# A change to a kernel

A Trainium2 kernel in Tile. Each change is traced through the code before it is run; then its result is given, and at the end why.

## The inputs

From the reference program:

~~~python
D_MODEL = 1024
BATCH = 1
SEQ = 512
DEPTH = 1
CHUNK = 64
N_META = 16
META_PAD = CHUNK - N_META
Q_BLOCK = 128
FOX_HEADS = 8
FOX_HEAD_DIM = 64
FOX_WIDTH = FOX_HEADS * FOX_HEAD_DIM
GDN_HEADS = 8
GDN_HEAD_DIM = 64
GDN_WIDTH = GDN_HEADS * GDN_HEAD_DIM
GDN_CONV = 4
D_FF = 2816
FFN_CONV = 3
IN_SPLITS = (3 * FOX_WIDTH, FOX_HEADS, 3 * GDN_WIDTH, GDN_WIDTH, GDN_HEADS, GDN_HEADS, 2 * D_MODEL)
IN_WIDTH = 3 * FOX_WIDTH + FOX_HEADS + 4 * GDN_WIDTH + 2 * GDN_HEADS + 2 * D_MODEL
RMS_EPS = 1e-6
NEG_INF = -1e30
kernel_name = "hybrid_fox_gdn_convffn_meta"
_first_inputs = setup_inputs
_narrow_inputs = setup_inputs
~~~

The reference program's inputs, by name, type and shape:

~~~text
x: float32 [1, 512, 1024]
meta_tokens: float32 [16, 1024]
w_in: float32 [1, 1024, 5656]
fgt_bias: float32 [1, 8]
gdn_conv_w: float32 [1, 4, 1536]
gdn_a_log: float32 [1, 8]
gdn_dt_bias: float32 [1, 8]
gdn_norm_w: float32 [1, 64]
gate_bias: float32 [1, 2048]
w_branch_fox: float32 [1, 512, 1024]
w_branch_gdn: float32 [1, 512, 1024]
w_out: float32 [1, 1024, 1024]
norm_mix_w: float32 [1, 1024]
norm_ffn_w: float32 [1, 1024]
ffn_w_up: float32 [1, 1024, 5632]
ffn_conv_w: float32 [1, 3, 5632]
ffn_conv_b: float32 [1, 5632]
ffn_w_down: float32 [1, 2816, 1024]
norm_final_w: float32 [1024]
~~~

## The kernel

This version passes the check below. Parts that the changes do not touch are left out, as marked.

~~~python
import math
from contextlib import ExitStack, nullcontext
import numpy as np
import concourse.bass as bass
import concourse.tile as tile
from concourse import mybir
from concourse._compat import with_exitstack
from concourse.bass_isa import ReduceOp
from concourse.masks import make_identity
F32 = mybir.dt.float32
F32R = mybir.dt.float32r
I32 = mybir.dt.int32
# ... lines 13 to 17 left out
P = 128
D = 1024
KT = D // P
T = 528
NM = 16
OFF = 14
TO = T - OFF
# ... lines 25 to 27 left out
NCH = 9
C = 64
TP = NCH * C
EPS = 1e-6
GATES = list(range(8, 16)) + list(range(8))
TMPB = {'y': 2, 'cv': 2, 'th': 1, 'sq': 1}
SZB = 2
SOLVEP = 300
BF_A = 3
BFM = (0, 1, 3)
BPARTS = 1
INORDER = ()
W0K = 2
CC_AT = 1
N_WARM = 8
LAG = 0
X_AHEAD = 1
XPRIO = 1000
CSTQ = 1
# ... lines 47 to 53 stand in the diff
SOON_W = 200
SOON_E = 200
SOON_B = 100
F2B = 4
# ... lines 58 to 78 stand in the diff
        if dbg is not None:
            dbg(nc, name, ap)
    keep = ctx.enter_context(tc.tile_pool(name="keep", bufs=1))
    wraw = ctx.enter_context(tc.tile_pool(name="wraw", bufs=3))
    whi = ctx.enter_context(tc.tile_pool(name="whi", bufs=2))
    wlo = ctx.enter_context(tc.tile_pool(name="wlo", bufs=2))
    dram = ctx.enter_context(tc.tile_pool(name="dram", bufs=1, space=DRAM))
    mmp = ctx.enter_context(tc.tile_pool(name="mmp", bufs=3, space=PSUM))
    cst = keep.tile([P, C_N], F32, name="cst")
    prm = keep.tile([P, PG_N], F32, name="prm")
    ident = keep.tile([P, P], F32, name="ident")
    ones = keep.tile([P, P], F32, name="ones")
    epsb = keep.tile([P, 2], F32, name="epsb")
    dve.memset(ones, 1.0)
    dve.memset(epsb[:, 0:1], EPS)
    dve.memset(epsb[:, 1:2], 64.0 * EPS)
    make_identity(nc, ident)
    warm = mmp.tile([P, 512], F32, tag="mm", name="ps_warm")
    for i in range(N_WARM):
        pe.matmul(warm[:, 0:P], ident, ident, start=True, stop=True)
    def weights(src, k, name, eng=None, parts=1, cut=True):
        n = k * P
        raw = wraw.tile([P, 8 * P], F32, tag="raw", name=f"raw_{name}")
        hi = whi.tile([P, 8 * P], F32R, tag="hi", name=f"hi_{name}")
        lo = wlo.tile([P, 8 * P], F32R, tag="lo", name=f"lo_{name}")
        step = n // parts
# ... lines 105 to 107 left out
        with tc.high_priority(offset=SOON_W):
            for a in range(0, n, step):
                act.activation(hi[:, a:a + step], raw[:, a:a + step], AF.Copy)
                (eng or dve).tensor_tensor(lo[:, a:a + step], raw[:, a:a + step], hi[:, a:a + step].bitcast(F32), op=ALU.subtract)
        return hi, lo
    def product(ps, wh, wl, xh, xl, k0, k, a, b, first=True, last=True, w0=0):
        for i in range(k):
            ws = slice((w0 + i) * P, (w0 + i + 1) * P)
            pe.matmul(ps, wh[:, ws], xh[:, k0 + i, a:b], start=first and i == 0, stop=False)
            pe.matmul(ps, wh[:, ws], xl[:, k0 + i, a:b], start=False, stop=False)
            pe.matmul(ps, wl[:, ws], xh[:, k0 + i, a:b], start=False, stop=last and i == k - 1)
# ... lines 119 to 123 left out
    def norm_scale(pl, y, parts, n):
        v = pl.tile([P, n], F32, tag="nv", bufs=1, name="nv")
        t = pl.tile([P, n], F32, tag="nt", bufs=1, name="nt")
        for ps, a, b in parts:
            act.activation(y[:, a:b], ps, AF.Ln, scale=1.0 / D, bias=epsb[:, 0:1])
            dve.tensor_scalar(v[:, a:b], ps, 1.0 / D, EPS, op0=ALU.mult, op1=ALU.add)
        act.activation(y, y, AF.Exp, scale=-0.5)
        dve.tensor_tensor(t, y, y, op=ALU.mult)
        dve.scalar_tensor_tensor(t, t, -0.5, v, op0=ALU.mult, op1=ALU.mult)
        dve.scalar_tensor_tensor(y, t, 1.5, y, op0=ALU.add, op1=ALU.mult)
    ld = dram.tile([NCH, 4, P, C], F32, name="ld")
# ... lines 135 to 140 left out
    qd = dram.tile([12, P, T], F32, name="qd")
# ... lines 142 to 145 left out
    def bank(tag, name):
        return gps.tile([P, 512], F32, tag=tag, name=name, bufs=2 if tag == "a" else 3)
# ... lines 148 to 150 left out
    xh = projp.tile([P, KT, T], F32R, name="xh")
    xl = projp.tile([P, KT, T], F32R, name="xl")
    rstd = projp.tile([P, T], F32, name="rstd")
    rstdh = projp.tile([P, T], F32, name="rstdh")
    HALF = ((0, 264), (264, T))
    HALFO = ((OFF, OFF + 258), (OFF + 258, T))
    early = [(0, p) for p in range(4)] + [(1, g) for g in GATES[:N_EARLY]]
    early[X_AT:X_AT] = [(2, j) for j in range(3, 3 + N_FOX)]
    order, rest = list(range(9)), [(13, 17, 33)[kind] + i for kind, i in early]
    for step in PLAN.split():
# ... lines 161 to 166 left out
    for p in range(4):
        order += [33 + j for j in range(max(3 * p, 3 + N_FOX), 3 * p + 3)]
        order += [late_gates.pop(0) for _ in range(min(LATE[p], len(late_gates)))]
    order += late_gates
    ready, begun = {}, {}
    def w_in_tile(i):
        ready[i] = weights(w_in[i].rearrange("p k c -> p (k c)"), KT, f"in{i}", dve)
    def begin(i, halves, banks="mm"):
# ... lines 175 to 179 left out
        for h, (a, b) in enumerate(halves):
            tag = banks if isinstance(banks, str) else banks[h]
            ps = mmp.tile([P, 512], F32, tag="mm", name=f"ps_in{i}") if tag == "mm" else bank(tag, f"ps_in{i}")
# ... lines 183 to 194 left out
    with tc.tile_pool(name="inp", bufs=1) as inp:
        xr = inp.tile([P, KT, T], F32, name="xr")
        nc.scalar.dma_start(prm, par)
        w01, raw01 = [], []
        for i in range(2):
            raw01.append(wraw.tile([P, 8 * P], F32, tag="raw", name=f"raw_in{i}"))
            w01.append((inp.tile([P, 8 * P], F32R, name="hi_in0"), inp.tile([P, 8 * P], F32R, name="lo_in0")) if i == 0 else
                       (whi.tile([P, 8 * P], F32R, tag="hi", name="hi_in1"), wlo.tile([P, 8 * P], F32R, tag="lo", name="lo_in1")))
# ... lines 203 to 212 left out
        for k in range(KT):
            g = prm[:, PG_MIX + k:PG_MIX + k + 1]
            with tc.high_priority(offset=XPRIO):
                act.activation(xh[:, k, :], xr[:, k, :], AF.Copy, scale=g)
                if k in w01_at:
                    for i in range(2):
                        hi, lo = w01[i]
                        act.activation(hi[:, w01_at[k]], raw01[i][:, w01_at[k]], AF.Copy)
                dve.scalar_tensor_tensor(xl[:, k, :], xr[:, k, :], g, xh[:, k, :].bitcast(F32), op0=ALU.mult, op1=ALU.subtract)
                if k in w01_at:
                    for i in range(2):
                        hi, lo = w01[i]
# ... lines 225 to 240 left out
        parts = []
# ... lines 242 to 267 left out
        act.activation(gt, gt, AF.Tanh, bias=gbh[:, i:i + 1])
# ... lines 269 to 289 left out
    def fox_tiles(pl, pairs):
# ... lines 291 to 293 left out
        for h2 in range(2):
# ... lines 295 to 297 left out
        pool.tensor_copy(vh[:, :, 1, :], ones[:, 0:1].unsqueeze(2).broadcast_to([P, 5, C]))
# ... lines 299 to 304 left out
    def fox_q(p):
# ... lines 306 to 314 left out
        for h2 in range(2):
            r, q = slice(h2 * C, (h2 + 1) * C), slice((1 - h2) * C, (2 - h2) * C)
            act.activation(QH[r, h2, :], qf[r, 2:TO], AF.Copy)
            act.activation(QH[q, h2, :], qf[r, 2:TO], AF.Copy)
            dve.tensor_tensor(QL[r, h2, :], qf[r, 2:TO], QH[r, h2, :].bitcast(F32), op=ALU.subtract)
    def fox_k(p):
# ... lines 321 to 324 left out
        if 0 < p and 3 * p + 1 < 3 + N_FOX:
            nc.sync.dma_start(kf[:, 0:T], qd[3 * p + 1, :, 0:T])
# ... lines 327 to 329 left out
        for h2 in range(2):
            r, q = slice(h2 * C, (h2 + 1) * C), slice((1 - h2) * C, (2 - h2) * C)
            act.activation(KS[r, h2, 0:T], kf[r], AF.Copy)
            dve.tensor_tensor(KS[q, h2, 0:T], kf[r], KS[r, h2, 0:T].bitcast(F32), op=ALU.subtract)
    def fox_v(p):
        vf = fox.tmp(f"vf{p}")
        VH, VL = fox.vh[p], fox.vl[p]
        def evac(ps, a, b):
            dve.tensor_tensor(vf[:, a:b], ps, rstd[:, a:b], op=ALU.mult)
        if 0 < p and 3 * p + 2 < 3 + N_FOX:
            nc.sync.dma_start(vf[:, 0:T], qd[3 * p + 2, :, 0:T])
        else:
            project(35 + 3 * p, HALF, evac)
        pv = fox.bank("ps_fv")
        pw = fox.bank("ps_fw")
        for j in range(4):
            pe.transpose(pv[:, j * P:(j + 1) * P], vf[:, j * P:(j + 1) * P], ident)
        pe.transpose(pw[0:NM, 0:P], vf[:, SEQ:T], ident)
        act.activation(fox.vt[p], pv[0:NM, 0:P], AF.Copy)
        for ps, js, n in ((pv, slice(0, 4), P), (pw, slice(4, 5), NM)):
            src = ps[0:n, 0:(js.stop - js.start) * P].rearrange("p (j a c) -> p j a c", a=2, c=C)
            hi, lo = VH[0:n, js, 0:3:2, :], VL[0:n, js, 0:3:2, :]
            act.activation(hi, src, AF.Copy)
            dve.tensor_tensor(lo, src, hi.bitcast(F32), op=ALU.subtract)
    def fox_scores(p, h2):
# ... lines 355 to 357 left out
        for j, (c0, n, m0, dw, so, po) in enumerate(KTL):
            np_ = P if j < 4 else NM
            ps = fox.bank("ps_s")
            ks = slice(j * P, j * P + np_)
            pe.matmul(ps[0:np_, m0:], ks_[:, h2, ks], qh[:, h2, m0:], start=True, stop=False)
            pe.matmul(ps[0:np_, m0:], ks_[:, h2, ks], ql[:, h2, m0:], start=False, stop=True)
            nb = negc[0:np_, j, h:h + 1]
            mask = cst[0:np_, C_M0:C_M0 + dw] if j == 0 else cst[0:np_, C_M1:C_M1 + dw]
            dve.scalar_tensor_tensor(s[0:np_, so:so + dw], ps[0:np_, c0:c0 + dw], nb, mask,
                                     op0=ALU.add, op1=ALU.add)
            if n > dw:
                act.activation(s[0:np_, so + dw:so + n], ps[0:np_, c0 + dw:], AF.Identity, bias=nb)
            if j == 1:
                if MXC:
                    act.activation(mx[:, 0:c0], s[:, 0:c0], AF.Copy)
# ... lines 373 to 379 left out
        for j, (c0, n, m0, dw, so, po) in enumerate(KTL):
            np_ = P if j < 4 else NM
            dve.tensor_tensor(s[0:np_, so:so + n], s[0:np_, so:so + n], mb[0:np_, c0:], op=ALU.subtract)
        act.activation(s[:, 0:1328], s[:, 0:1328], AF.Exp, scale=0.5)
        act.activation(s[0:NM, 1328:], s[0:NM, 1328:], AF.Exp, scale=0.5)
        return s
    def fox_values(p, h2, s, den):
        VH, VL, PH, PL = fox.vh[p], fox.vl[p], PHb[h2], PLb[h2]
        r, q = slice(h2 * C, (h2 + 1) * C), slice((1 - h2) * C, (2 - h2) * C)
        for np_, a, b, po in ((P, 0, 1184, 0), (P, 1184, 1328, 1296), (NM, 1328, NS, 1440)):
            hi, lo = PH[0:np_, po:po + b - a], PL[0:np_, po:po + b - a]
            act.activation(hi, s[0:np_, a:b], AF.Copy)
            dve.tensor_tensor(lo, s[0:np_, a:b], hi.bitcast(F32), op=ALU.subtract)
        o = fps.tile([P, 512], F32, tag="o", bufs=2, name="ps_fo")
        vs = slice(h2, h2 + 2)
        for j, (c0, n, m0, dw, so, po) in enumerate(KTL):
            pr = slice(po - (c0 - m0), po + n)
            for t, (v, w) in enumerate(((VH, PH), (VH, PL), (VL, PH))):
                pe.matmul(o[:, m0:], v[:, j, vs, :].rearrange("p a c -> p (a c)"), w[:, pr],
                          start=j == 0 and t == 0, stop=j == 4 and t == 2)
        n = 1 if p < 3 else C
        act.activation(den[r.start:r.start + n], o[q.start:q.start + n], AF.Copy)
        act.activation(ofT[r, p, 2:], o[r], AF.Copy)
    with ExitStack() as gctx:
        gp = gctx.enter_context(tc.tile_pool(name="gp", bufs=1))
        subp = proj_ctx.enter_context(tc.tile_pool(name="sp", bufs=1, side="right"))
        ep_ctx = ExitStack()
        ep = ep_ctx.enter_context(tc.tile_pool(name="ep", bufs=1, side="right"))
        def tmp(tag, name):
            return ep.tile([P, T], F32, tag=tag, name=name, bufs=TMPB[tag])
        def main(ap):
            return ap.rearrange("p (n c) -> p n c", c=C)
        hmE = ep.tile([104, P], F32R, name="hmE")
        pool.memset(hmE.bitcast(F32), 0.0)
        dve.tensor_copy(hmE[0:40].rearrange("p (a b) -> p a b", b=C),
# ... lines 415 to 423 stand in the diff
        R1, R2, KB, AB = [], [], [], ep.tile([104, 2, TP], F32R, name="AB")
        def chunk_constants():
            for i in range(2):
                r1 = ep.tile([104, 4, 2, C], F32R, name=f"r1_{i}")
                pool.tensor_tensor(r1, cst[0:104, C_R1:C_R1 + 128].rearrange("p (b c) -> p b c", b=2).unsqueeze(1).broadcast_to([104, 4, 2, C]),
                                   cst[0:104, C_PM:C_PM + 4].unsqueeze(2).unsqueeze(3).broadcast_to([104, 4, 2, C]), op=ALU.mult)
                R1.append(r1)
                r2 = ep.tile([104, 2, C], F32R, name=f"r2_{i}")
                pool.tensor_tensor(r2, cst[0:104, C_R2:C_R2 + C].unsqueeze(1).broadcast_to([104, 2, C]),
                                   cst[0:104, C_HM2:C_HM2 + 2].unsqueeze(2).broadcast_to([104, 2, C]), op=ALU.mult)
                R2.append(r2)
                kb = ep.tile([P, 4, P], F32, name=f"kb_{i}")
# ... lines 436 to 442 stand in the diff
        def evac_small(ps, a, b):
            t = VB.rearrange("p a b c -> p (a b c)")[:, 512 + a:512 + b]
            dve.tensor_tensor(t[0:72, :b - a], ps[0:72, :], rstd[0:72, a:b], op=ALU.mult)
            sc, bi = cst[0:72, C_SG:C_SG + 1], sbs
            if a == 0:
                act.activation(xs[:, 0:NM], t[0:72, 0:NM], AF.Identity, scale=sc, bias=bi)
                act.activation(xs[:, P:P + 248], t[0:72, NM:264], AF.Identity, scale=sc, bias=bi)
            else:
                act.activation(xs[:, P + 248:], t[0:72, :264], AF.Identity, scale=sc, bias=bi)
        project(0, HALF, evac_small)
        W = 5 * 24
        ps = bank("a", "ps_t")
        for j in range(5):
            pe.transpose(ps[:, j * 72:(j + 1) * 72], xs[:, j * P:(j + 1) * P], ident[0:72, 0:72])
        sx, sp, se, s2, sr = (og[:, 640 + i * W:640 + (i + 1) * W] for i in range(5))
        sx, sp = (t.rearrange("p (a b) -> p a b", b=24) for t in (sx, sp))
        for g in range(3):
            dve.tensor_copy(sx[:, :, g * 8:(g + 1) * 8],
                            ps[:, 0:360].rearrange("p (j g) -> p j g", g=72)[:, :, g * 32:g * 32 + 8])
        sxf = sx.rearrange("p a b -> p (a b)")
        act.activation(se, sxf, AF.Abs)
        act.activation(se, se, AF.Exp, scale=-1.0)
        dve.tensor_scalar(s2, se, 2.0, None, op0=ALU.add)
        dve.reciprocal(s2, s2)
        dve.tensor_tensor(se, se, s2, op=ALU.mult)
        dve.tensor_tensor(s2, se, se, op=ALU.mult)
        dve.tensor_scalar(sr, s2, 1.0 / 17, None, op0=ALU.mult)
        for m in (15, 13, 11, 9, 7, 5, 3):
            dve.scalar_tensor_tensor(sr, sr, 1.0 / m, s2, op0=ALU.add, op1=ALU.mult)
        dve.tensor_scalar(s2, se, 2.0, None, op0=ALU.mult)
# ... lines 473 to 506 stand in the diff
        CUT = NM + 256
        def gdn_tile(kind, pair, ss=None):
            idx = kind * 4 + pair
            y = tmp("y", f"y{idx}")
            def evac(ps, a, b):
                dve.tensor_tensor(y[:, a:b], ps, rstdh[:, a:b], op=ALU.mult)
            project(1 + idx, HALF, evac)
            cw = prm[:, PG_GC + 4 * idx:PG_GC + 4 * idx + 4]
            a = tmp("cv", f"cv{idx}")
            act.activation(a, y[:, 0:T], AF.Copy, scale=cw[:, 3:4])
            for j in range(1, 4):
                dve.scalar_tensor_tensor(a[:, j:], y[:, 0:T - j], cw[:, 3 - j:4 - j], a[:, j:],
                                         op0=ALU.mult, op1=ALU.add)
            th = tmp("th", f"th{idx}")
            act.activation(th, a, AF.Tanh)
            if kind == 2:
                dve.scalar_tensor_tensor(a, th, 1.0, a, op0=ALU.add, op1=ALU.mult)
                return a
            d0, d1 = kq[:, pair, kind, 0, 0:NM], kq[:, pair, kind, 1:, :]
            dve.scalar_tensor_tensor(d0, th[:, 0:NM], 1.0, a[:, 0:NM], op0=ALU.add, op1=ALU.mult)
            dve.scalar_tensor_tensor(d1, main(th[:, NM:]), 1.0, main(a[:, NM:]), op0=ALU.add, op1=ALU.mult)
            sq = tmp("sq", f"sq{idx}")
            sqh, sql = (subp.tile([P, 1024], F32R, tag=t, name=n)[:, 0:T] for t, n in (("LS", f"sqh{idx}"), ("X", f"sql{idx}")))
            for t in (sqh, sq):
                act.activation(t[:, 0:NM], d0, AF.Square)
                act.activation(main(t[:, NM:T]), d1, AF.Square)
            dve.tensor_tensor(sql, sq, sqh.bitcast(F32), op=ALU.subtract)
            sel = selR[:, pair * 8:pair * 8 + 8]
            for i, t in enumerate((sqh, sql)):
                first, last = pair == 0 and i == 0, pair == 3 and i == 1
                pe.matmul(ss[0][0:8, 0:CUT], sel, t[:, 0:CUT], start=first, stop=last)
# ... lines 538 to 544 stand in the diff
                    t0 = NM + i * P if w == P else 0
                    pe.transpose(pv[0:w, i * P:(i + 1) * P], v[:, t0:t0 + w], ident)
                for i in range(2 if w == P else 1):
                    ns, r, w2 = slice(1 + i, NCH, 2) if w == P else slice(0, 1), slice(i * C, i * C + min(w, C)), min(w, C)
# ... lines 549 to 596 stand in the diff
            r1, r2, kb = R1[n % 2], R2[n % 2], KB[n % 2]
            for p in range(4):
                act.activation(r1[0:40, p], AB[0:40, :, cols].bitcast(F32), AF.Copy, scale=cst[0:40, C_PM + p:C_PM + p + 1])
            for h2 in range(2):
                act.activation(r2[64:104, h2], AB[64:104, 0, cols].bitcast(F32), AF.Copy, scale=cst[64:104, C_HM2 + h2:C_HM2 + h2 + 1])
            for h2 in range(2):
                rows = slice(h2 * C, (h2 + 1) * C)
                act.activation(kb[rows, :, rows], kq[rows, :, 0, n, :], AF.Copy)
            r1f = r1.rearrange("p a b c -> p (a b c)")
            pd = bank("a", "ps_d")
            pe.matmul(pd, r2.rearrange("p a b -> p (a b)"), r1f, start=True, stop=True)
            dx = ep.tile([P, 512], F32, tag="dx", bufs=2, name="dx")
            act.activation(dx, pd, AF.Exp)
            pa = bank("b", "ps_e")
            pe.matmul(pa, hmE, r1f, start=True, stop=True)
            ex = ep.tile([P, 512], F32, tag="ex", bufs=2, name="ex")
            act.activation(ex, pa, AF.Exp)
            pk = bank("b", "ps_kk")
            for p in range(4):
                pe.matmul(pk[:, p * P:(p + 1) * P], kb[:, p, :], kq[:, p, :, n, :],
                          start=True, stop=True)
            dve.tensor_tensor(LA[:, n].rearrange("p a b c -> p (a b c)"), pk, dx, op=ALU.mult)
            if n % 2 == 0 and n < NCH - 1:
                pt = bank("a", "ps_kt")
                for p in range(4):
                    pe.transpose(pt[:, p * P:(p + 1) * P], kq[:, p, 0, n:n + 2, :].rearrange("p a b -> p (a b)"), ident)
# ... lines 623 to 630 stand in the diff
            dve.tensor_tensor(kqn, kqn, ex.rearrange("p (a b c) -> p a b c", a=4, b=2), op=ALU.mult)
        LA2 = LA.rearrange("p n q w c -> p (n q) w c")
        def solve(L, Y, m, sub):
            np_ = L.shape[0]
            pool.memset(Y, 0.0)
            pool.memset(Y.rearrange("p a b -> p (a b)")[:, 0::m + 1], 1.0)
            for j in range(m - 1):
                w = m - 1 - j
                t = sub()[0:np_, 0:(j + 1) * w].rearrange("p (a b) -> p a b", b=w)
                dve.tensor_tensor(t, L[:, j, j + 1:].unsqueeze(1).broadcast_to([np_, j + 1, w]),
                                  Y[:, 0:j + 1, j:j + 1].broadcast_to([np_, j + 1, w]), op=ALU.mult)
                dve.tensor_tensor(Y[:, 0:j + 1, j + 1:], Y[:, 0:j + 1, j + 1:], t, op=ALU.subtract)
        def solve_meta():
            L0, X0 = (subp.tile([P, 1024], F32, tag=t, name=n)[0:8, 0:256].rearrange("p (a b) -> p a b", b=16)
                      for t, n in (("LS", "L0"), ("X", "X0")))
# ... lines 646 to 649 left out
            for h2 in range(2):
                nc.sync.dma_start(LA[h2 * C:h2 * C + 16, 0, :, 0, 0:16],
                                  x0d[h2 * 4:h2 * 4 + 4].rearrange("m s c -> s m c"))
        TZ = gp.tile([P, 32, 32], F32, name="TZ")
        def solve_blocks(_):
            LS, X = (subp.tile([P, 1024], F32, tag=n, name=n).rearrange("p (a b) -> p a b", b=32) for n in ("LS", "X"))
# ... lines 656 to 658 left out
            with tc.high_priority(offset=SOLVEP):
                solve(LS, X, 32, lambda: subp.tile([P, 256], F32, tag="sub", name="sub"))
                act.activation(LS[0:C], X[0:C].rearrange("p s c -> p c s"), AF.Copy)
            nc.sync.dma_start(td, LS[0:C])
            nc.sync.dma_start(xd, X)
# ... lines 664 to 669 left out
        def join_blocks(g):
            ms = range(g * 16, g * 16 + 16)
            pz = bank("a", "ps_z3")
# ... lines 673 to 676 left out
            for r in range(0, P, C):
                act.activation(TZ[r + 32:r + C, ms.start:ms.stop], pz[r + 32:r + C].rearrange("p (a b) -> p a b", b=32),
                               AF.Copy, scale=-1.0)
            pz = bank("a", "ps_z4")
# ... lines 681 to 684 left out
            for r in range(0, P, C):
                act.activation(LA2[r:r + 32, 4 + ms.start:4 + ms.stop, 0, 32:],
                               pz[r:r + 32].rearrange("p (a b) -> p a b", b=32), AF.Copy)
        S = gp.tile([P, 4, C], F32, name="S")
        ssn_, rsn_, rsv_ = (gp.tile([P, 3, 3, 4], F32, name=n) for n in ("ssn", "rsn", "rsv"))
        rst_ = gp.tile([P, 3, 3, 4], F32, name="rst")
        ON = []
        def heads(ps, o, lhsT, rhs, pairs, start=True, stop=True):
            for p in pairs:
                for h2 in range(2):
                    rows = slice(h2 * C, (h2 + 1) * C)
                    pe.matmul(ps[rows, o + p * C:o + (p + 1) * C], lhsT(rows, p), rhs[rows, p, :],
                              start=start is True or start == p, stop=stop, skip_group_check=start is not True)
        def chunk_step(n):
            p1, p2 = bank("b", "ps_1"), bank("b", "ps_2")
            kt = KTn[n] if n < NCH - 1 else None
            vn = gp.tile([P, 4, C], F32, tag="vn", bufs=2, name="vn")
            scd = r = None
            if n:
                r = gp.tile([P, 4, C], F32, tag="r", bufs=2, name="r")
                if n < NCH - 1:
                    scd = gp.tile([P, 4, C], F32, tag="scd", bufs=2, name="scd")
                    dve.tensor_tensor(scd, S, cd[:, :, n:n + 1].broadcast_to([P, 4, C]), op=ALU.mult)
            with tc.high_priority(offset=URGENT):
                for g in range(0, 4, GRP):
                    pairs, ps, pc = range(g, g + GRP), slice(g, g + GRP), slice(g * C, (g + GRP) * C)
                    if n:
                        heads(p1, 0, lambda rows, p: kq[rows, p, 0, n, :], S, pairs)
                        dve.tensor_tensor(r[:, ps], VB[:, n, ps], p1[:, pc].rearrange("p (a b) -> p a b", b=C), op=ALU.subtract)
                    heads(p1, 256, lambda rows, p: LA[rows, n, p, 0, :], r if n else VB[:, 0], pairs)
                    if n:
                        heads(p2, 0, lambda rows, p: kq[rows, p, 1, n, :], S, pairs, start=0, stop=False)
                    act.activation(vn[:, ps].rearrange("p a b -> p (a b)"), p1[:, 256 + g * C:256 + (g + GRP) * C], AF.Copy)
                    if n < NCH - 1:
                        heads(p1, 0, lambda rows, p: kt[rows, p, :], vn, pairs)
                        src = p1[:, pc].rearrange("p (a b) -> p a b", b=C)
                        if n:
                            dve.tensor_tensor(S[:, ps], scd[:, ps], src, op=ALU.add)
                        else:
                            dve.tensor_copy(S[:, ps], src)
            heads(p2, 0, lambda rows, p: LA[rows, n, p, 1, :], vn, range(4), start=None if n else 0)
            o = gp.tile([P, 256], F32, tag="o", bufs=4, name="o")
            act.activation(o, p2[:, 0:256], AF.Copy)
            sq = gp.tile([P, 256], F32, tag="osq", name="osq")
            act.activation(sq, o, AF.Square)
            dve.tensor_reduce(ssn_[:, n // 3, n % 3, :], sq.rearrange("p (a b) -> p a b", b=C), axis=AX.X, op=ALU.add)
            ON.append(o)
        def chunk_norm(i):
            ssn, rsn, rsv, t = (t[:, i] for t in (ssn_, rsn_, rsv_, rst_))
            dve.tensor_scalar(rsv, ssn, 1.0 / C, EPS, op0=ALU.mult, op1=ALU.add)
            dve.tensor_scalar(t.bitcast(I32), rsv.bitcast(I32), 1, None, op0=ALU.logical_shift_right)
            dve.tensor_scalar(rsn.bitcast(I32), t.bitcast(I32), -1.0, float(0x5f3759df), op0=ALU.mult, op1=ALU.add)
            for _ in range(3):
                dve.tensor_tensor(t, rsn, rsn, op=ALU.mult)
                dve.scalar_tensor_tensor(t, t, -0.5, rsv, op0=ALU.mult, op1=ALU.mult)
                dve.scalar_tensor_tensor(rsn, t, 1.5, rsn, op0=ALU.add, op1=ALU.mult)
        def chunk_out(n):
            o = ON[n]
            o3 = o.rearrange("p (a b) -> p a b", b=C)
            dve.tensor_tensor(o3, o3, rsn_[:, n // 3, n % 3, :].unsqueeze(2).broadcast_to([P, 4, C]), op=ALU.mult)
            po = bank("a", "ps_o")
            for j in range(2):
                pe.transpose(po[:, j * P:(j + 1) * P], o[:, j * P:(j + 1) * P], ident)
            lo, w, first = (0, 2, OFF) if n == 0 else (2 + (n - 1) * C, C, 0)
            sz = gp.tile([P, 4, C], F32, tag="sz", bufs=SZB, name="sz")[:, :, 0:w]
            nc.sync.dma_start(sz, zd[:, :, lo:lo + w].rearrange("q p c -> p q c"))
            dve.scalar_tensor_tensor(ogT[:, :, lo:lo + w],
                                     po[:, 0:256].rearrange("p (a b) -> p a b", b=C)[:, :, first:first + w],
                                     prm[:, PG_NW:PG_NW + 1], sz, op0=ALU.mult, op1=ALU.mult)
# ... lines 754 to 793 left out
    with ExitStack() as fctx:
# ... lines 795 to 797 left out
        fps = fps_ctx.enter_context(tc.tile_pool(name="fps", bufs=1, space=PSUM, reuse_waits="tile"))
# ... lines 799 to 810 left out
        fox.pool, fox.bufs = fp, 2
        fox.tmp = lambda name: (fox.fx.tile([P, T], F32, tag="tmp", bufs=2, name=name) if name in FXT
                                else f2.tile([P, T], F32, tag="tmp", name=name))
        fox.bank = lambda name: fps.tile([P, 512], F32, tag="s", bufs=3, name=name)
# ... lines 815 to 818 left out
        for h2 in range(2):
# ... lines 820 to 896 left out
        dve.tensor_tensor(lo, src, hi.bitcast(F32), op=ALU.subtract)
# ... lines 898 to 912 left out
    for e in range(KT):
        wh, wl, w0 = branch_weights(w_bg, "bg", e)
# ... lines 915 to 924 left out
    h2 = late.tile([P, KT, TO], F32, name="h2")
# ... lines 926 to 928 left out
    with ExitStack() as bctx:
# ... lines 930 to 950 left out
        for e in range(KT):
            wh, wl, w0, pss = begun_bf.pop(e, None) or (*branch_weights(w_bf, "bf", e), None)
# ... lines 953 to 986 left out
        parts = []
        for a, b in HO:
            ps = mmp.tile([P, 512], F32, tag="mm", name="ps_n2")[:, :b - a]
            pe.matmul(ps, ones, acc[:, a:b], start=True, stop=True)
            parts.append((ps, a, b))
        with tc.high_priority():
            norm_scale(bp, rstd2, parts, TO)
        note("h2", h2.rearrange("p a b -> p (a b)"))
    rb_ctx.close()
    mix_ctx.close()
    with ExitStack() as uctx:
# ... lines 998 to 1003 left out
        def up_tile(i):
            wh, wl = weights(w_up[i].rearrange("p k c -> p (k c)"), KT, f"up{i}")
# ... lines 1006 to 1010 left out
            w = prm[:, PG_FC + 3 * i:PG_FC + 3 * i + 3]
            o = utmp(f"v{i}")[:, 0:SEQ]
            act.activation(o, y[:, 2:], AF.Identity, scale=w[:, 2:3], bias=prm[:, PG_FB + i:PG_FB + i + 1])
            dve.scalar_tensor_tensor(o, y[:, 1:TO - 1], w[:, 1:2], o, op0=ALU.mult, op1=ALU.add)
            dve.scalar_tensor_tensor(o, y[:, 0:SEQ], w[:, 0:1], o, op0=ALU.mult, op1=ALU.add)
            return o
        for f in range(FT):
# ... lines 1018 to 1022 left out
            if f == 0:
                note("act0", g)
        acc = ap.tile([P, SEQ], F32, name="acc3")
        rstd3 = ap.tile([P, SEQ], F32, name="rstd3")
        def down_weights(e, c):
            k0, kn = ((0, 8), (8, 8), (16, 6))[c]
            return k0, kn, weights(w_down[e, :, k0:k0 + kn].rearrange("p k c -> p (k c)"), kn, f"dn{e}_{c}")
        def residual(e, ps, a, b):
            h3 = h2[:, e, 2 + a:2 + b]
            dve.tensor_tensor(h3, h3, ps, op=ALU.add)
            if e == 0:
                act.activation(acc[:, a:b], h3, AF.Square)
            else:
                sq = utmp("sq3")[:, 0:b - a]
                act.activation(sq, h3, AF.Square)
                if e < KT - 1 or a == 0:
                    pool.tensor_tensor(acc[:, a:b], acc[:, a:b], sq, op=ALU.add)
            act.activation(h3, h3, AF.Copy, scale=prm[:, PG_FIN + e:PG_FIN + e + 1])
            return sq if e else None
        ln_exp_table()
        for e in range(KT - 1):
            ps = mmp.tile([P, 512], F32, tag="mm", name="ps_dn")
            for c in range(3):
                k0, kn, (wh, wl) = down_weights(e, c)
                product(ps, wh, wl, fh, fl, k0, kn, 0, SEQ, first=c == 0, last=c == 2)
            residual(e, ps, 0, SEQ)
        dw = {}
        def last_half(a, b, parts):
            for c, i, n in parts:
                if c not in dw or (a and c == 0):
                    dw[c] = down_weights(KT - 1, c)
                k0, kn, (wh, wl) = dw[c]
                first, last = (c, i) == (2 if a else 0, 0), (c, i + n) == ((0, 8) if a else (2, 6))
                product(ps[a], wh, wl, fh, fl, k0 + i, n, a, b, first=first, last=last, w0=i)
        def scaled(i, a, b):
            h3 = h2[:, 2 * i:2 * i + 2, 2 + a:2 + b]
            dve.tensor_tensor(h3, h3, rstd3[:, a:b].unsqueeze(1).broadcast_to([P, 2, b - a]), op=ALU.mult)
            (nc.sync if i % 2 else nc.scalar).dma_start(out[:, 2 * i:2 * i + 2, a:b], h3)
        ps = {a: mmp.tile([P, 512], F32, tag="mm", name="ps_dn")[:, 0:256] for a in (0, 256)}
# ... lines 1062 to 1065 left out
        with tc.high_priority():
            residual(KT - 1, ps[0], 0, 256)
            with behind(pe):
                pe.matmul(pn[0], ones, acc[:, 0:256], start=True, stop=True)
# ... lines 1070 to 1073 left out
        pe.matmul(pn[256], ones, acc[:, 256:SEQ], start=True, stop=False)
        last_half(256, SEQ, TAIL2)
        with tc.high_priority():
            sq = residual(KT - 1, ps[256], 256, SEQ)
            pe.matmul(pn[256], ones, sq, start=False, stop=True)
# ... lines 1079 to 1085 left out
def _tiles(w):
    k, n = w.shape
    return np.ascontiguousarray(w.reshape(k // P, P, n // P, P).transpose(2, 1, 0, 3))
def _twos(t):
    n, p, k, m = t.shape
    return np.ascontiguousarray(t.reshape(n // 2, 2, p, k, m).transpose(0, 2, 1, 3, 4).reshape(n // 2, p, 2 * k, m))
def _cols(v):
    return v.reshape(-1, P).T
def _constants():
    r = np.arange(P)
    live = (r % 32) < 8
    hm = (live[:, None] & ((r % 2)[:, None] == np.arange(2))).astype(np.float32)
    pm = (live[:, None] & (((r % 8) // 2)[:, None] == np.arange(4))).astype(np.float32)
    sg = np.where(r < 64, -1.0, 1.0).astype(np.float32)[:, None]
    sel = (np.arange(8)[None, None, :] == 2 * np.arange(4)[None, :, None] + (r // C)[:, None, None])
    s, c = (r % C)[:, None], np.arange(C)[None, :]
    rows = np.concatenate([np.arange(8, 32), np.arange(40, 64), np.arange(72, 88)])
    mask = np.zeros((P, 2, C))
    mask[rows] = np.stack([np.where(s[:C] < c, 0.0, NEG), np.where(s[:C] <= c, 0.0, NEG)], 1)
    pick = np.zeros((P, C))
    pick[rows] = np.eye(C)
    pm[rows], hm2 = 1.0, hm.copy()
    hm2[rows] = 1.0
    lhs, rhs = live & (r < C), live & (r >= C)
    r1, r2 = mask + rhs[:, None, None], pick + lhs[:, None]
    ab = np.where((r < 32)[:, None, None], mask, 0.0)
    ab[72:88, 0] = pick[72:88]
# ... lines 1113 to 1119 stand in the diff
    w = a["w_in"][0]
    small = np.zeros((D, P), np.float32)
    small[:, 0:8] = w[:, 1536:1544]
    small[:, 32:40] = w[:, 3592:3600]
    small[:, 64:72] = w[:, 3600:3608]
    q0 = 1544
    chan = np.arange(512).reshape(2, 2, 2, C).transpose(0, 2, 1, 3).reshape(-1)
    fox = [w[:, j * 512 + p * P:j * 512 + (p + 1) * P] for p in range(4) for j in range(3)]
    w_in = np.concatenate([small, w[:, q0 + 512:q0 + 1024], w[:, q0:q0 + 512], w[:, q0 + 1024:q0 + 1536],
                           w[:, 3080:3592][:, chan], w[:, 3608:5656]] + fox, 1)
    up = a["ffn_w_up"][0].reshape(D, 2, FT, P).transpose(0, 2, 1, 3).reshape(D, 2 * DFF)
    fc = a["ffn_conv_w"][0].reshape(3, 2, FT, P).transpose(3, 2, 1, 0).reshape(P, 2 * FT * 3)
    fb = a["ffn_conv_b"][0].reshape(2, FT, P).transpose(2, 1, 0).reshape(P, 2 * FT)
    gcw = a["gdn_conv_w"][0].reshape(4, 3, 4, P)[:, [1, 0, 2]].transpose(3, 1, 2, 0).reshape(P, 48)
# ... lines 1134 to 1141 stand in the diff
    return {
        "xT": np.ascontiguousarray(x.T.reshape(KT, P, T).transpose(1, 0, 2)),
        "w_in": _tiles(w_in),
        "w_bg": _twos(_tiles(a["w_branch_gdn"][0][chan])),
        "w_bf": _twos(_tiles(a["w_branch_fox"][0])),
        "w_out": _tiles(a["w_out"][0]),
# ... lines 1148 to 1156 stand in the diff
    nc = bacc.Bacc("TRN2", target_bir_lowering=False, num_devices=1)
    arrays = layout(inputs)
    args = [nc.dram_tensor(n, arrays[n].shape, F32, kind="ExternalInput").ap() for n in _INS]
    out = nc.dram_tensor("out", (P, KT, SEQ), F32, kind="ExternalOutput").ap()
    with tile.TileContext(nc, schedule_with_timeline_sim=True) as tc:
        hybrid_block(tc, *args, out)
    r = run_bass_kernel_spmd(nc, [arrays], core_ids=[0])
    got = r.results[0]["out"]
    return np.ascontiguousarray(got.transpose(2, 1, 0).reshape(1, SEQ, D))
~~~

## The check

Each version is built for the chip and then run in the instruction-level simulator with its race detector on. The run must end, and the outputs must be finite and agree with the reference within bounds. A version can fail by a data race, a semaphore race, a deadlock, NaN or inf, wrong values, a read of memory that it has not written, or a refusal by the build. The simulator fills memory that was never written with NaN and refuses most reads of bytes that still belong to an earlier tile. Tile gives a tile its slot at its first write; tiles of one tag take their slots in the order in which the code first writes them, while other ready work may be reordered; a deadlock over slots is found when the kernel is built. The race detector takes semaphore waits and drains, with what follows from them, as order. Queue order serves between TensorE's matmuls and transposes, except in the row-tile case below; on another engine it does not order a compute instruction's write after an earlier compute instruction's read, whatever the distance. It also counts as data races, when nothing orders them, two engines on one PSUM bank and 32-partition quadrant, reads included; two matmuls from different row tiles of one tiling mode into one bank and quadrant; and two Pool instructions in which different Q7 cores both read or both write the same 16 partitions, the cores being counted from each operand's start partition. A wait on an engine's compute instruction covers its earlier compute instructions. Most reads of SBUF or PSUM bytes last written under another tensor's name are refused, padding included.

## Change 1, to the kernel above

~~~diff
--- before.py
+++ after.py
@@ -47,7 +47,7 @@
 MXC = 1
 FQP = 200000
 FXT = ("qf2", "kf2")
-LATE = (0, 3, 3, 2)
+LATE = (1, 3, 2, 2)
 BEHIND = 0
 URGENT = 100000
 FOXP = 100000
@@ -58,21 +58,24 @@
 GRP = 4
 N_EARLY = 11
 N_FOX = 3
-X_AT = 4
+X_AT = 6
 TAIL1 = [(2, 0, 6), (1, 0, 2)]
 TAIL2 = [(1, 2, 6), (0, 0, 8)]
 TAIL_N = 1
-PLAN = "p0 m v0 p1 v1 v2 p2 p3 p4 p5 v3 p6 p7 p8 f t0 F F s0 f f q0 f u0 k0 f u1 w0 f s1 f f s2 s3 s4 s5 f a0 f f F f s6 a1 f s7 s8 f f"
+PLAN = "p0 m v0 p1 v1 v2 p2 p3 p4 p5 v3 p6 p7 p8 f t0 F F s0 f f f q0 f u0 k0 u1 w0 f s1 f f s2 s3 s4 s5 f a0 f f F F s6 a1 f s7 s8 f f"
 NEG = -1e30
 LN_EXP = "natural_log_exp_and_others"
-PG_MIX, PG_FFN, PG_FIN, PG_GB, PG_SB, PG_AL, PG_NW = 0, 8, 16, 24, 40, 41, 42
-PG_GC, PG_FC, PG_FB = 43, 91, 223
-PG_N = 267
+PG_MIX, PG_FFN, PG_FIN, PG_GB, PG_SB, PG_AL, PG_NW = 0, 8, 16, 24, 40, 41, 49
+PG_GC, PG_FC, PG_FB = 50, 98, 230
+PG_N = 274
 C_HM, C_PM, C_SG, C_SEL, C_M0, C_M1, C_HM2, C_R1, C_R2, C_AB = 0, 2, 6, 7, 39, 151, 279, 281, 409, 473
 C_N = 601
+AR = 104
+T_X = 6 * 128
+T_M = T_X + 5 * 2 * AR
 @with_exitstack
 def hybrid_block(ctx: ExitStack, tc: tile.TileContext, xT, w_in, w_bg, w_bf, w_out, w_up, w_down,
-                 par, consts, out, dbg=None):
+                 par, consts, tabs, out, dbg=None):
     nc = tc.nc
     act, dve, pool, pe = nc.scalar, nc.vector, nc.gpsimd, nc.tensor
     def note(name, ap):
@@ -415,9 +418,8 @@
                         cst[0:40, C_HM:C_HM + 2].unsqueeze(2).broadcast_to([40, 2, C]))
         selR = ep.tile([P, 32], F32R, name="selR")
         pool.tensor_copy(selR, cst[:, C_SEL:C_SEL + 32])
-        nA = gp.tile([8, 1], F32, name="nA")
-        act.activation(nA, prm[0:8, PG_AL:PG_AL + 1], AF.Exp)
-        dve.tensor_scalar(nA, nA, -1.0, None, op0=ALU.mult)
+        eA = gp.tile([P, 8], F32, name="eA")
+        act.activation(eA, prm[:, PG_AL:PG_AL + 8], AF.Exp)
         sbs = gp.tile([72, 1], F32, name="sbs")
         dve.tensor_tensor(sbs, prm[0:72, PG_SB:PG_SB + 1], cst[0:72, C_SG:C_SG + 1], op=ALU.mult)
         VB = gp.tile([P, NCH, 4, C], F32, name="VB")
@@ -436,7 +438,7 @@
                 pool.memset(kb, 0.0)
                 KB.append(kb)
             for w in range(2):
-                pool.tensor_copy(main(AB[:, w]), cst[0:104, C_AB + w * C:C_AB + (w + 1) * C].unsqueeze(1).broadcast_to([104, NCH, C]))
+                pool.tensor_copy(AB[:, w, 0:C], cst[0:104, C_AB + w * C:C_AB + (w + 1) * C])
         og = ogT.rearrange("p a b -> p (a b)")
         xs = og[0:72, 0:5 * P]
         pool.memset(xs[:, 0:P], 0.0)
@@ -473,34 +475,63 @@
         dve.scalar_tensor_tensor(sr, sr, 1.0, s2, op0=ALU.add, op1=ALU.mult)
         dve.scalar_tensor_tensor(sp.rearrange("p a b -> p (a b)"), sxf, 0.0, sr, op0=ALU.max, op1=ALU.add)
         LA = gp.tile([P, NCH, 4, 2, C], F32, name="LA")
-        rows = LA.rearrange("p a b c d -> p (a b c d)")
-        lf, lnb, g, smask, cs, c528, gc, lnk = (rows[0:8, i * TP:(i + 1) * TP] for i in range(8))
-        lnq = lf
-        psm = bank("a", "ps_m")
-        for gi, (row, sc) in enumerate(((lf, -1.0), (lnb, -1.0), (g, nA))):
-            pr = bank("a", "ps_r")
-            pe.transpose(psm[0:8, gi * P:(gi + 1) * P], sp[:, 0, gi * 8:(gi + 1) * 8], ident)
-            for j in range(4):
-                pe.transpose(pr[0:8, j * P:(j + 1) * P], sp[:, j + 1, gi * 8:(gi + 1) * 8], ident)
-            dve.tensor_scalar(row[:, 0:NM], psm[0:8, gi * P:gi * P + NM], sc, None, op0=ALU.mult)
-            dve.tensor_scalar(row[:, NM:C], psm[0:8, gi * P + NM:gi * P + C], 0.0, None, op0=ALU.mult)
-            dve.tensor_scalar(row[:, C:], pr[0:8, :], sc, None, op0=ALU.mult)
-        pool.memset(smask, 1.0)
-        dve.tensor_tensor_scan(cs, smask, lf, 0.0, op0=ALU.mult, op1=ALU.add)
-        dve.tensor_copy(c528[:, 0:NM], cs[:, 0:NM])
-        dve.tensor_copy(c528[:, NM:T], cs[:, C:])
-        pool.memset(main(smask)[:, :, 0:1], 0.0)
-        dve.tensor_tensor_scan(gc, smask, g, 0.0, op0=ALU.mult, op1=ALU.add)
+        LAf = LA.rearrange("p a b c d -> p (a b c d)")
+        tab = LAf[:, 2304:2304 + T_M + 1]
+        nc.sync.dma_start(tab, tabs)
+        within, later0, later1, upto, in0, in1 = (tab[:, i * P:(i + 1) * P] for i in range(6))
+        X = tab[:, T_X:T_M].rearrange("p (j w r) -> p j w r", w=2, r=AR)
+        dve.tensor_scalar(sp[:, 0], sp[:, 0], tab[:, T_M:T_M + 1], None, op0=ALU.mult)
+        sp0, sp1, sp2 = (sp[:, :, i * 8:(i + 1) * 8] for i in range(3))
+        at = 640 + 5 * W
+        g, gc, gb, gl, t0, t1 = (og[:, at + i * 40:at + (i + 1) * 40].rearrange("p (j h) -> p j h", h=8) for i in range(6))
+        before = og[:, at + 240:at + 272].rearrange("p (j h) -> p j h", h=8)
+        dve.scalar_tensor_tensor(g, sp2, -1.0, eA.unsqueeze(1).broadcast_to([P, 5, 8]), op0=ALU.mult, op1=ALU.mult)
+        dve.tensor_copy(before[:, 0], sp0[:, 0])
+        for j in range(1, 4):
+            dve.tensor_tensor(before[:, j], before[:, j - 1], sp0[:, j], op=ALU.add)
         negc = mixp.tile([P, 5, 8], F32, name="negc")
         ps = bank("a", "ps_c")
-        for j in range(5):
-            w = min(P, T - j * P)
-            pe.transpose(ps[0:w, j * 8:(j + 1) * 8], c528[:, j * P:j * P + w], ident[0:8, 0:8])
-        dve.tensor_scalar(negc[:, 0:4], ps[:, 0:32].rearrange("p (a b) -> p a b", b=8), -2.0, None, op0=ALU.mult)
-        dve.tensor_scalar(negc[0:16, 4], ps[0:16, 32:40], -2.0, None, op0=ALU.mult)
-        note("c528", c528[:, 0:T])
-        note("gc", gc)
-        note("lnb", lnb)
+        for k, (lhs, rhs, a, b) in enumerate(((later0, sp0[:, 1:5], 0, 4), (upto, sp0[:, 0:1], 0, 1),
+                                              (later1, sp0[:, 1:5], 1, 5), (ones, before, 1, 5))):
+            pe.matmul(ps[:, a * 8:b * 8], lhs, rhs, start=k == 0, stop=k == 3, skip_group_check=True)
+        act.activation(negc.rearrange("p a b -> p (a b)"), ps[:, 0:40], AF.Copy, scale=2.0)
+        ps = bank("a", "ps_g")
+        for k, lhs in enumerate((within, in0, in1)):
+            pe.matmul(ps[:, k * 40:(k + 1) * 40], lhs, g, start=True, stop=True)
+        act.activation(gc.rearrange("p a b -> p (a b)"), ps[:, 0:40], AF.Copy)
+        tot = ps[:, 40:120].rearrange("p (i j h) -> p i j h", i=2, h=8)
+        cd = gp.tile([P, 4, NCH], F32, name="cd")
+        for h2 in range(2):
+            r = slice(h2 * C, (h2 + 1) * C)
+            act.activation(cd[r, :, 0], tot[r, 0, 0, h2:8:2], AF.Exp)
+            for i in range(2):
+                act.activation(cd[r, :, 1 + i:NCH:2], tot[r, i, 1:5, h2:8:2].rearrange("p j a -> p a j"), AF.Exp)
+        for i in range(2):
+            r = slice(i * C, (i + 1) * C)
+            dve.tensor_tensor(gl[r], tot[r, i], gc[r], op=ALU.subtract)
+        dve.tensor_tensor(gb, gc, sp1, op=ALU.subtract)
+        tokf = gp.tile([P, 5, 2, 8], F32, name="tokf")
+        act.activation(tokf[:, :, 0, :], sp1, AF.Exp, scale=-1.0)
+        def token_log(kind, ss, sc):
+            row, bi = xs[0:8], epsb[0:8, kind:kind + 1]
+            act.activation(row[:, 0:NM], ss[0][0:8, 0:NM], AF.Ln, scale=sc, bias=bi)
+            act.activation(row[:, P:P + 256], ss[0][0:8, NM:CUT], AF.Ln, scale=sc, bias=bi)
+            act.activation(row[:, P + 256:], ss[1][0:8, 0:256], AF.Ln, scale=sc, bias=bi)
+            ps = bank("a", "ps_l")
+            for j in range(5):
+                pe.transpose(ps[:, j * 8:(j + 1) * 8], row[:, j * P:(j + 1) * P], ident[0:8, 0:8])
+            return ps[:, 0:40].rearrange("p (j h) -> p j h", h=8)
+        def to_rows(w, parts, n):
+            for t, c in parts:
+                hi = X[:, :, w, c:c + 8]
+                dve.tensor_copy(hi.bitcast(F32R), t)
+                dve.tensor_tensor(X[:, :, w, c + 32:c + 40].bitcast(F32R), t, hi, op=ALU.subtract)
+            ps, pm = bank("a", "ps_x"), bank("a", "ps_xm")
+            for j in range(1, 5):
+                pe.transpose(ps[0:n, (j - 1) * P:j * P], X[:, j, w, 0:n], ident)
+            pe.transpose(pm[0:n, 0:P], X[:, 0, w, 0:n], ident)
+            act.activation(AB[0:n, w, C:], ps[0:n, :], AF.Copy)
+            act.activation(AB[0:n, w, 0:NM], pm[0:n, 0:NM], AF.Copy)
         kq = gp.tile([P, 4, 2, NCH, C], F32, name="kq")
         pool.memset(kq[:, :, :, 0, NM:], 0.0)
         pool.memset(VB[:, 0], 0.0)
@@ -538,7 +569,6 @@
                 pe.matmul(ss[1][0:8, 0:256], sel, t[:, CUT:], start=first, stop=last)
         def v_tile(p):
             v = gdn_tile(2, p)
-            beta = tokf[:, :, 0, :].rearrange("p n (a b) -> p n a b", b=2)[:, :, p, :]
             for m, w in ((4, P), (1, NM)):
                 pv = bank("a", "ps_vt")
                 for i in range(m):
@@ -549,48 +579,29 @@
                     for h2 in range(2):
                         dve.tensor_tensor(VB[h2 * C:h2 * C + w2, ns, p, :],
                                           pv[r, 0:m * P].rearrange("p (n h c) -> p n h c", h=2, c=C)[:, :, h2, :],
-                                          beta[0:w2, ns, h2].unsqueeze(2).broadcast_to([w2, m, C]), op=ALU.mult)
+                                          tokf[r, 1:5, 0, 2 * p + h2].unsqueeze(2).broadcast_to([w2, m, C]) if w == P else
+                                          tokf[0:w2, 0:1, 0, 2 * p + h2].unsqueeze(2).broadcast_to([w2, m, C]), op=ALU.mult)
         if CC_AT < 0:
             with behind(pool):
                 chunk_constants()
-        for kind, row, sc in ((0, lnk, 1.0), (1, lnq, 64.0)):
+        for kind, sc in ((0, 1.0), (1, 64.0)):
             ss = [bank("b", "ps_ss"), bank("b", "ps_ss")]
             for pair in range(4):
                 gdn_tile(kind, pair, ss)
             if kind == CC_AT:
                 with behind(pool):
                     chunk_constants()
-            bi = epsb[0:8, kind:kind + 1]
-            act.activation(row[:, 0:C], ss[0][0:8, 0:C], AF.Ln, scale=sc, bias=bi)
-            act.activation(row[:, C:C + 256], ss[0][0:8, NM:CUT], AF.Ln, scale=sc, bias=bi)
-            act.activation(row[:, C + 256:], ss[1][0:8, 0:256], AF.Ln, scale=sc, bias=bi)
+            ln = token_log(kind, ss, sc)
+            if kind == 0:
+                dve.scalar_tensor_tensor(t0, ln, -0.5, gb, op0=ALU.mult, op1=ALU.add)
+                dve.scalar_tensor_tensor(t1, ln, -0.5, gc, op0=ALU.mult, op1=ALU.subtract)
+                dve.scalar_tensor_tensor(gl, ln, -0.5, gl, op0=ALU.mult, op1=ALU.add)
+                act.activation(tokf[:, :, 1, :], gl, AF.Exp)
+                to_rows(0, ((t0, 0), (t1, 64)), AR)
+            else:
+                dve.scalar_tensor_tensor(t0, ln, -0.5, gc, op0=ALU.mult, op1=ALU.add)
+                to_rows(1, ((t0, 0),), 40)
         note("kq", kq.rearrange("p a b c d -> p (a b c d)"))
-        ar, br, kl = [g, smask], cs, c528
-        bh = ep.tile([8, TP], F32R, tag="bh", bufs=1, name="bh")
-        dve.tensor_tensor(kl, gc, lnb, op=ALU.add)
-        dve.scalar_tensor_tensor(ar[0], lnk, -0.5, kl, op0=ALU.mult, op1=ALU.add)
-        dve.scalar_tensor_tensor(ar[1], lnq, -0.5, gc, op0=ALU.mult, op1=ALU.add)
-        dve.scalar_tensor_tensor(br, lnk, -0.5, gc, op0=ALU.mult, op1=ALU.subtract)
-        dve.tensor_tensor(main(kl), main(br), main(gc)[:, :, C - 1:C].broadcast_to([8, NCH, C]), op=ALU.add)
-        for w in range(2):
-            dve.tensor_copy(AB[0:8, w], ar[w])
-            dve.tensor_tensor(AB[32:40, w], ar[w], AB[0:8, w].bitcast(F32), op=ALU.subtract)
-        dve.tensor_copy(bh, br)
-        dve.tensor_copy(AB[64:72, 0], bh.bitcast(F32))
-        dve.tensor_tensor(AB[96:104, 0], br, bh.bitcast(F32), op=ALU.subtract)
-        tokf = gp.tile([C, NCH, 2, 8], F32, name="tokf")
-        ps = bank("a", "ps_f")
-        for n in range(NCH):
-            for w, row in enumerate((lnb, kl)):
-                pe.transpose(ps[0:C, (n * 2 + w) * 8:(n * 2 + w + 1) * 8], row[:, n * C:(n + 1) * C], ident[0:8, 0:8])
-        act.activation(tokf, ps[0:C, 0:144].rearrange("p (a b c) -> p a b c", a=NCH, b=2), AF.Exp)
-        cdr = gp.tile([8, 4, NCH], F32, name="cdr")
-        dve.tensor_tensor(cdr, main(gc)[:, :, C - 1].unsqueeze(1).broadcast_to([8, 4, NCH]),
-                          cst[0:8, C_PM:C_PM + 4].unsqueeze(2).broadcast_to([8, 4, NCH]), op=ALU.mult)
-        ps = bank("a", "ps_cd")
-        pe.matmul(ps[:, 0:36], hmE[0:8].bitcast(F32), cdr.rearrange("p a b -> p (a b)"), start=True, stop=True)
-        cd = gp.tile([P, 4, NCH], F32, name="cd")
-        act.activation(cd.rearrange("p a b -> p (a b)"), ps[:, 0:36], AF.Exp)
         KTn = []
         def chunk_pre(n):
             cols = slice(n * C, (n + 1) * C)
@@ -623,8 +634,9 @@
                 for i in range(2):
                     kt = gp.tile([P, 4, C], F32, tag="kt", bufs=NCH - 1, name="kt")
                     ptv = pt[i * C:(i + 1) * C].rearrange("p (a b c) -> p a b c", b=2, c=C)
+                    tr = slice(0, C) if n + i == 0 or (n + i) % 2 else slice(C, P)
                     for h2 in range(2):
-                        f = tokf[:, n + i, 1, :].rearrange("p (a b) -> p a b", b=2)[:, :, h2].unsqueeze(2).broadcast_to([C, 4, C])
+                        f = tokf[tr, (n + i + 1) // 2, 1, h2:8:2].unsqueeze(2).broadcast_to([C, 4, C])
                         dve.tensor_tensor(kt[h2 * C:(h2 + 1) * C], ptv[:, :, h2, :], f, op=ALU.mult)
                     KTn.append(kt)
             kqn = kq[:, :, :, n, :]
@@ -1113,7 +1125,11 @@
     m0 = np.where(r[:, None] <= np.arange(112)[None, :] + NM, 0.0, NEG)
     m1 = np.where(r[:, None] <= np.arange(128)[None, :], 0.0, NEG)
     parts = [hm, pm, sg, sel.reshape(P, 32), m0, m1, hm2, r1.reshape(P, 2 * C), r2, ab.reshape(P, 2 * C)]
-    return np.ascontiguousarray(np.concatenate([q.astype(np.float32) for q in parts], 1))
+    t, u = r[:, None], r[None, :]
+    sums = [(t <= u) & (t // C == u // C), t <= u - NM, t <= u + P - NM, t <= u, t + 0 * u < C, t + 0 * u >= C]
+    abt = np.tile(ab[:AR].transpose(2, 1, 0), (2, 1, 1))
+    tabs = [*sums, np.tile(abt[:, None], (1, 5, 1, 1)).reshape(P, -1), t < NM]
+    return [np.ascontiguousarray(np.concatenate([q.astype(np.float32) for q in p], 1)) for p in (parts, tabs)]
 def layout(inputs):
     a = {k: np.asarray(v) for k, v in inputs.items()}
     x = np.concatenate([a["meta_tokens"], a["x"][0]], 0)
@@ -1134,8 +1150,7 @@
     sb = np.zeros((P, 1), np.float32)
     sb[0:8, 0] = a["fgt_bias"][0]
     sb[64:72, 0] = a["gdn_dt_bias"][0]
-    al = np.zeros((P, 1), np.float32)
-    al[0:8, 0] = a["gdn_a_log"][0]
+    al = np.broadcast_to(a["gdn_a_log"][0], (P, 8))
     nw = np.concatenate([a["gdn_norm_w"][0]] * 2)[:, None]
     par = np.concatenate([_cols(a["norm_mix_w"][0]), _cols(a["norm_ffn_w"][0]), _cols(a["norm_final_w"]),
                           _cols(a["gate_bias"][0]), sb, al, nw, gcw, fc, fb], 1)
@@ -1148,9 +1163,10 @@
         "w_up": _tiles(up),
         "w_down": _tiles(a["ffn_w_down"][0]),
         "par": np.ascontiguousarray(par),
-        "consts": _constants(),
+        "consts": _constants()[0],
+        "tabs": _constants()[1],
     }
-_INS = ["xT", "w_in", "w_bg", "w_bf", "w_out", "w_up", "w_down", "par", "consts"]
+_INS = ["xT", "w_in", "w_bg", "w_bf", "w_out", "w_up", "w_down", "par", "consts", "tabs"]
 def kernel(**inputs):
     import concourse.bacc as bacc
     from concourse.bass_utils import run_bass_kernel_spmd
~~~

### Trace

1. The diff in order.
   - LATE, X_AT and PLAN: projection and prefetch order only.
   - PG_*: `al` grows from one column to eight. T_X, T_M and AR are new, and so is argument `tabs`.
   - `nA` becomes `eA` [P,8].
   - `chunk_constants`: the AB fill shrinks to `AB[:, w, 0:C]`.
   - Row-form cumulative sums give way to matmuls against `tab` (in LA), scratch in `og`, banks "a" `ps_c` and `ps_g`, `cd`, and `tokf` [P,5,2,8].
   - `token_log` and `to_rows` are added, and `v_tile` indexes tokf differently.
   - The kind loop calls `token_log` and `to_rows`. The old AB, tokf and cd block after it is removed.
   - `chunk_pre` indexes tokf by half block. `_constants` returns two arrays.

2. PLAN and LATE. The f and F steps after `p8` number 18 before and 18 after, and `early` holds 4 + 11 + 3 = 18. Five gates are left for LATE: the old split was 0,3,2,0 and the new one is 1,3,1,0. The interpreter of PLAN is left out, so nothing more is claimed.

3. Parameter columns. AL covers 41..48, NW is 49, GC is 50..97, FC is 98..229 (132 columns), and FB is 230..273. PG_N = 274. The concatenation `sb, al, nw, gcw, fc, fb` matches, and `al` is (P,8). Closed.

4. Table size. Six 128-column sums make 768, then 5*2*104 = 1040, then one mask column: 1809. `tab` takes LAf 2304..4112 of 4608. `tabs` is (128,1809), and `*args, out` matches the new signature. Are its bytes written before the first read? `nc.sync.dma_start(tab, tabs)` comes first in program order, under LA's own name. LA[:, n] for n >= 4 is written later in `chunk_pre`, and Tile's tracking orders that after the X reads. Closed.

5. Scratch in og. `sr` ends at 640 + 600 = 1240. The six 40-column fields end at 1480 and `before` ends at 1512. og has 4*514 = 2056 columns. Closed.

6. negc. Output token j*128+u must sum sp0 over all tokens up to it. Block j+1, row r, sits at 16+128j+r, so r <= u-16: `later0` with blocks 1..4 into columns 0..31. Block j needs r <= u+112: `later1` into 8..39. Block 0 for j = 0 is `upto`. All whole earlier blocks come from `ones` with `before[j-1]`. The sign is +2, since lf = -sp0. Complete.

7. Written bits in `ps_c`. k=0 has start, clears the bank's bits and sets columns 0..31. k=1 adds at 0..7. k=2 adds at 8..31 and overwrites 32..39, where the bit is clear. k=3 adds at 8..39. That is the rule in the Trainium skill's PSUM page (add where set, overwrite where clear). `ps_g` has three complete one-matmul groups on disjoint columns, so clearing bits loses nothing. Closed.

8. gc, tot and cd. `within` sums inside each 64-row half. `tot` columns 40..119 are [2,5,8]. cd column 0 comes from block 0. Columns 1,3,5,7 come from i=0 and 2,4,6,8 from i=1, four each, heads h2::2. All nine columns are written on both partition halves. `gl` is tot minus gc per half. Rows past 16 of block 0 are zeroed by the mask column. Closed.

9. tokf readers. `v_tile` with w=P reads `tokf[r, 1:5, 0, 2p+h2]` for chunks 1+i::2, which is shape [64,4]. With w=NM it reads [16,1]. In `chunk_pre`, chunk 0 gives block 0 low, chunk 1 block 1 low, chunk 2 block 1 high, chunk 7 block 4 low. Do two SBUF inputs of one DVE operation start in different quadrants? No: `pv` and `ptv` are in PSUM, so each has one SBUF tensor input. Closed.

10. token_log. Row columns 0..15, 128..383 and 384..639 are written. Columns 16..127 hold the zeros of `pool.memset(xs[:, 0:P], 0.0)`, since `evac_small` touches only 0..15 there. Five [8,128] transposes fill 40 columns. No NaN source appears.

11. to_rows. For w=0, X columns 0..7, 32..39, 64..71 and 96..103 are replaced, and the rest hold the transposed constants. The copies write `AB[0:104, 0, 64:576]` and `AB[0:104, 0, 0:16]`. For w=1 rows 0..39 are written. `chunk_pre` reads only `AB[0:40, :, cols]` and `AB[64:104, 0, cols]`, so the unwritten w=1 rows 40..103 stay unread. Slots of tag "a" (2): ps_l is read by t0, t1 and gl, all issued before ps_x, so ps_xm can take the slot ps_l frees. Closed.

12. AB columns 0..63 have two writers: who is last? `chunk_constants` runs `pool.tensor_copy(AB[:, w, 0:C], cst[...])` for both w. The old order was constants inside the loop, then all live rows after the loop. The new order with `CC_AT = 1`:
    - kind 0: four gdn tiles; `kind == CC_AT` is false; `token_log`; `to_rows(0, ...)` writes `AB[0:104, 0, 0:16]` with the live values.
    - kind 1: four gdn tiles; `kind == CC_AT` is true, so `chunk_constants()` copies the constants over `AB[:, 0, 0:64]`. Only then does `to_rows(1, ...)` write w=1.

    Could the `CC_AT < 0` call have come first instead? CC_AT is 1 and no hunk alters it. Could `behind(pool)` move the copy before the kind 0 write? Tile keeps overlapping writes to one tile in program order, so the constants land last. Columns 64..575 are not touched by this copy.

13. What columns 0..15 hold afterwards. In `_constants`, `ab` has the mask for rows below 32, where live rows are zero, and pick in 72..87. So rows 0..7, 32..39, 64..71 and 96..103 of w=0 become 0. For chunk 0 this replaces t0 = -0.5 ln|k|² + gc + ln beta, and t1 = -0.5 ln|k|² - gc, by 0. Everything stays finite, and every byte is written.

14. Reach of the fault. `chunk_pre(0)` builds r1 and r2 from these columns and `LA[:, 0] = pk * dx`. The w=0 matrix loses key normalisation, beta and decay; the w=1 matrix loses the s-side factor. `solve_meta` inverts the wrong matrix, `chunk_step(0)` uses it for `vn`, and `vn` goes into S through KTn[0]. S is read by chunk 1 (`heads(p1, 0, ..., S)`) and carried on. The q-side outputs of tokens 14 and 15 are also wrong and enter the kept range from OFF = 14. KTn[0] itself is right, since tokf does not pass through AB.

15. Weighing. No race, slot cycle, unwritten read or refused operand was found in the printed lines. The certain fault on every schedule is step 12: program order makes the Pool copy the last writer of the meta columns for w=0. The forecast is finite but wrong values through the state that the meta tokens leave. The remaining doubt is only whether decay shrinks the error below the bounds, which are not given.

Verdict before the run: it gives wrong values (chance of passing: 7 in 100).

### Result

The version produced NaN or inf.

~~~text
NonfiniteError: sub0_1149 has 3 nonfinite elements, 1.3392857142857142%
~~~

## Trying a fix

Step 12 found it. `sub0` has 3/0.01339 = 224 elements: 8 heads times 28 in `solve_meta`, where `(j + 1) * (15 - j)` is 28 at j = 1 or 13. The zeroed live rows leave keys unnormalised; likely j = 13, after twelve multiplying steps, overflows.

~~~diff
--- before.py
+++ after.py
@@ -438,6 +438,6 @@
                 pool.memset(kb, 0.0)
                 KB.append(kb)
-            for w in range(2):
-                pool.tensor_copy(AB[:, w, 0:C], cst[0:104, C_AB + w * C:C_AB + (w + 1) * C])
+        for w in range(2):
+            pool.tensor_copy(AB[:, w, 0:C], cst[0:104, C_AB + w * C:C_AB + (w + 1) * C])
         og = ogT.rearrange("p a b -> p (a b)")
         xs = og[0:72, 0:5 * P]
~~~

The fill now stands before both `to_rows` calls, so the live meta columns 0..15 are written last and columns 16..63 keep their constants. It needs only `cst` and `AB`, uses no new slot or bytes, and runs once. `CC_AT` no longer matters to `AB`. The remaining risk is a second fault in the new sums, tables or left-out lines, which this overflow could have hidden. Chance of passing: 85 in 100.

The patched version produced NaN or inf.

~~~text
NonfiniteError: dt.float32@ps_d_1077_set:[[512, 128], [1, 512]]_acted has 6912 nonfinite elements, 10.546875%
~~~

### A second try, on top of the first

The first fault is gone; its zeroed rows hid this one. The `Exp` of `ps_d` in `chunk_pre` has 6912 = 72 * 96 nonfinite elements: likely 72 of chunk 0's 128 (head, s) rows below 16, each over 48 pad columns for both w. There `to_rows` stops at `NM`, so `AB` keeps 0 in the live rows and no term cancels `-gc[s]`, and the exponent can pass 88. The old rows held the running `gc` over the pad, so the exponent had `gc[c] - gc[s]`. In the pad `gc` of token 15 would serve. Block 0 of `X` has it: the mask column zeroes `sp` there, `within` carries the sum on, `ln` is 0 from the zeroed `xs`, and the template rows repeat every 64. The block 0 copy must take C columns.

~~~diff
--- before.py
+++ after.py
@@ -532,5 +532,5 @@
             pe.transpose(pm[0:n, 0:P], X[:, 0, w, 0:n], ident)
             act.activation(AB[0:n, w, C:], ps[0:n, :], AF.Copy)
-            act.activation(AB[0:n, w, 0:NM], pm[0:n, 0:NM], AF.Copy)
+            act.activation(AB[0:n, w, 0:C], pm[0:n, 0:C], AF.Copy)
         kq = gp.tile([P, 4, 2, NCH, C], F32, name="kq")
         pool.memset(kq[:, :, :, 0, NM:], 0.0)
~~~

`pm` is filled over 128 columns, so the wider read is of written, finite values. Pad exponents become `gc[15] - gc[s]` plus the norm term, and the mask rows match the fill they replace. `kq` is zero over the pad, so `LA` there is a finite value times zero. No slot or bank changes. What remains is another hidden value fault in later chunks, or the bounds. Chance of passing: 88 in 100.

The patched version passed the check.

The run confirms that the pad columns were the second fault; the first fault had already gone with the moved fill. The patched version passed in the simulator and was not run on a chip. The two patches together cure both faults. That `sub0` belongs to `solve_meta` and overflowed by growth is inferred, because lines 646 to 649 are left out and no message names the step. The plan of the change is kept. The fill in its new place is now idle: `to_rows` overwrites all its bytes except rows 40 to 103 of w=1, which nothing printed reads. `to_rows` still has to wait for it.

## Why change 1 failed

The deciding rule for the first fault is Tile's dependency tracking: overlapping writes to one tile keep program order. Before the change the same fill was harmless, because the live rows were written after the whole loop over kind. A chip would execute the same ordered writes and compute the wrong matrix too.

The second fault is arithmetic. In an unmasked entry with c at or after s, `gc[c]` beside `-gc[s]` keeps the decay part of the exponent at or below zero, while `-gc[s]` alone can grow past what `exp` can hold. A later product with zero does not help: `exp` that overflows to inf, times a `pk` of 0, is NaN. Before the change the scan carried `gc` flat across the pad, since g was zero there, and all columns of the live rows were copied.

The trace in hindsight. Step 12 found the first cause. Step 13 went wrong at "Everything stays finite": it looked at the rows of `AB` only and assumed that the solve stays bounded. `dve.tensor_tensor(Y[:, 0:j + 1, j + 1:], Y[:, 0:j + 1, j + 1:], t, op=ALU.subtract)` feeds each result into the next product over 15 steps. With the normalisation gone, nothing in the code bounds that growth, so step 15 should have weighed overflow against wrong values; the exact magnitude depends on the inputs.

Step 11 also missed the padding of chunk 0. It asked whether the bytes of `AB` were written, not whether columns 16 to 63 held the values that the removed scan had left there. The failing version masked this hazard by zeroing the s-side rows as well.

To carry over. When a constant fill and live writes to one tile change order, list the last writer of each column range. If the lost values normalise a matrix, follow them through the recursive solve before calling the result finite, and check what the padding now holds against terms that used to cancel.
